# A change to a kernel

A Trainium2 kernel in raw Bass. Each change is traced through the code before it is run; then its result is given, and at the end why.

## The inputs

From the reference program:

~~~python
D_MODEL = 1024
BATCH = 1
SEQ = 512
DEPTH = 2
N_MIXERS = 2
Q_BLOCK = 128
NORM_EPS = 1e-6
FOX_HEADS = 16
FOX_HEAD_DIM = D_MODEL // FOX_HEADS
FOX_WIDTH = FOX_HEADS * FOX_HEAD_DIM
MLA_HEADS = 16
MLA_NOPE_DIM = 64
MLA_ROPE_DIM = 32
MLA_V_DIM = 64
MLA_Q_RANK = 384
MLA_KV_RANK = 256
ROPE_BASE = 10000.0
D_FF = 2816
CONV_WIDTH = 3
N_FOX_LAYERS = (DEPTH + 1) // 2
N_MLA_LAYERS = DEPTH // 2
kernel_name = 'hybrid_fox_mla_convffn_adaln'
_drawn_inputs = setup_inputs
def setup_inputs(seed: int = 0) -> dict:
    key = jax.random.key(seed)
    ks = jax.random.split(key, 20)
    D = D_MODEL
    nrm = jax.random.normal
    f32 = jnp.float32
    x = nrm(ks[0], (BATCH, SEQ, D), f32)
    c = nrm(ks[1], (BATCH, D), f32)
    ada_w = nrm(ks[2], (DEPTH, 2, D, 3 * D), f32) * D ** -0.5
    ada_b = 0.02 * nrm(ks[3], (DEPTH, 2, 3 * D), f32)
    fox_w_in = nrm(ks[4], (N_FOX_LAYERS, D, 3 * FOX_WIDTH + FOX_HEADS), f32) * D ** -0.5
    fox_w_in = fox_w_in.at[..., 3 * FOX_WIDTH:].multiply(0.1)
    fox_b_f = jnp.linspace(2.0, 6.0, FOX_HEADS, dtype=f32)[None, :] + 0.1 * nrm(ks[5], (N_FOX_LAYERS, FOX_HEADS), f32)
    fox_w_o = nrm(ks[6], (N_FOX_LAYERS, FOX_WIDTH, D), f32) * FOX_WIDTH ** -0.5
    mla_w_a = nrm(ks[7], (N_MLA_LAYERS, D, MLA_Q_RANK + MLA_KV_RANK + MLA_ROPE_DIM), f32) * D ** -0.5
    mla_g_q = 1.0 + 0.02 * nrm(ks[8], (N_MLA_LAYERS, MLA_Q_RANK), f32)
    mla_g_kv = 1.0 + 0.02 * nrm(ks[9], (N_MLA_LAYERS, MLA_KV_RANK), f32)
    mla_w_uq = nrm(ks[10], (N_MLA_LAYERS, MLA_Q_RANK, MLA_HEADS * (MLA_NOPE_DIM + MLA_ROPE_DIM)), f32) * MLA_Q_RANK ** -0.5
    mla_w_ukv = nrm(ks[11], (N_MLA_LAYERS, MLA_KV_RANK, MLA_HEADS * (MLA_NOPE_DIM + MLA_V_DIM)), f32) * MLA_KV_RANK ** -0.5
    mla_w_o = nrm(ks[12], (N_MLA_LAYERS, MLA_HEADS * MLA_V_DIM, D), f32) * (MLA_HEADS * MLA_V_DIM) ** -0.5
    ffn_w_in = nrm(ks[13], (DEPTH, D, 2 * D_FF), f32) * D ** -0.5
    ffn_conv_w = nrm(ks[14], (DEPTH, CONV_WIDTH, 2 * D_FF), f32) * CONV_WIDTH ** -0.5
    ffn_conv_b = 0.02 * nrm(ks[15], (DEPTH, 2 * D_FF), f32)
    ffn_w_out = nrm(ks[16], (DEPTH, D_FF, D), f32) * D_FF ** -0.5
    final_g = 1.0 + 0.02 * nrm(ks[17], (D,), f32)
    return {'x': x, 'c': c, 'ada_w': ada_w, 'ada_b': ada_b,
            'fox_w_in': fox_w_in, 'fox_b_f': fox_b_f, 'fox_w_o': fox_w_o,
            'mla_w_a': mla_w_a, 'mla_g_q': mla_g_q, 'mla_g_kv': mla_g_kv,
            'mla_w_uq': mla_w_uq, 'mla_w_ukv': mla_w_ukv, 'mla_w_o': mla_w_o,
            'ffn_w_in': ffn_w_in, 'ffn_conv_w': ffn_conv_w, 'ffn_conv_b': ffn_conv_b,
            'ffn_w_out': ffn_w_out, 'final_g': final_g}
def setup_inputs(seed=0):
    import zlib
    import numpy as np
    out = dict(_drawn_inputs(seed))
    spreads = {}
    factors = {'mla_g_q': 8.0, 'mla_g_kv': 8.0, 'ffn_conv_b': 3.645, 'final_g': 2.886}
    for name, (base, spread) in spreads.items():
        noise = np.random.default_rng([zlib.crc32(name.encode()), seed]).standard_normal(out[name].shape)
        drawn = base * np.exp(spread * noise) if base else spread * noise
        out[name] = jnp.asarray(drawn.astype(out[name].dtype))
    for name, factor in factors.items():
        out[name] = (out[name] * factor).astype(out[name].dtype)
    return out
~~~

## The kernel

This version passes the check below. Parts that the changes do not touch are left out, as marked.

~~~python
from contextlib import ExitStack
import numpy as np
import concourse.bass as bass
from concourse import mybir
F32 = mybir.dt.float32
F32R = mybir.dt.float32r
BF16 = mybir.dt.bfloat16
ALU = mybir.AluOpType
ACT = mybir.ActivationFunctionType
AX = mybir.AxisListType
P = 128
D = 1024
DT = D // P
S = 512
QB = S // P
HEADS = 16
HD = 64
PAIRS = HEADS // 2
ROPE = 32
MQ = HD + ROPE
QR, KVR = 384, 256
QRT, KVRT = QR // P, KVR // P
FF = 2816
FFT = FF // P
DOWN_K = (8, 7, 7)
# ... lines 26 to 28 left out
FOX_SCALE = float(HD) ** -0.5
MLA_SCALE = float(MQ) ** -0.5
MASKED = -1.0e30
C_FOX = 0
C_FOXO = C_FOX + 3 * PAIRS
C_UP0 = C_FOXO + DT
C_DOWN0 = C_UP0 + 2 * FFT
C_MA = C_DOWN0 + 3 * DT
C_KR = C_MA + QRT + KVRT
C_MLA = C_KR + 1
C_MLAO = C_MLA + 2 * HEADS
C_UP1 = C_MLAO + DT
# ... lines 41 to 48 stand in the diff
T_MA = T_DOWN0 + DT
T_KR = T_MA + QRT + KVRT
T_MLA = T_KR + 1
T_MLAO = T_MLA + 2 * HEADS
T_UP1 = T_MLAO + DT
T_DOWN1 = T_UP1 + 2 * FFT
T_UP, T_DOWN = (T_UP0, T_UP1), (T_DOWN0, T_DOWN1)
U_FOX, U_MLA = 0, HEADS * QB
FOX_TR = 2 * QB + 1
MLA_TR = QB + 1
R_FOX = 0
R_MLA = R_FOX + FOX_TR * PAIRS
# ... lines 61 to 67 left out
AW = 2 * D
GW = D // QB
GT = GW // P
GK = AW // D
BLOCKS = 4
BW = D // BLOCKS
BT = BW // P
GATE0 = DT // GK
A_LOADS = DT + DT // GK
NORM1_ADA = DT
UP_ADA = A_LOADS
UP_TILES = A_LOADS + DT // 2
NORM2_ADA = UP_ADA + UP_TILES
NORM5_ADA = NORM2_ADA + DT // 2
# ... lines 82 to 88 stand in the diff
                (1, 0): 2, (1, 2): 3, (1, 3): 4, (1, 5): 5, (2, 0): 6, (2, 2): 7, (2, 3): 8, (2, 5): 9}
V_C = 0
V_B = V_C + DT
V_GF = V_B + SUBS * MODT
V_GQ = V_GF + DT
# ... lines 94 to 108 left out
def build(nc, x, c, ada_w, ada_b, fox_w_in, fox_b_f, fox_w_o, mla_w_a, mla_g_q, mla_g_kv,
          mla_w_uq, mla_w_ukv, mla_w_o, ffn_w_in, ffn_conv_w, ffn_conv_b, ffn_w_out, final_g,
          rope, out):
    with ExitStack() as ctx:
        def sb(name, shape, dt):
            return ctx.enter_context(nc.sbuf_tensor(name, shape, dt))
        def sem(name):
            return ctx.enter_context(nc.semaphore(name))
        xT = sb("xT", [P, DT, S], F32)
        with nc.sbuf_tensor("first_ada", [P, DT * 2 * D], F32) as room:
            first_ada = room
        with nc.sbuf_tensor("below", [P, 2 * DT * S + FFT * S + DT * S], F32):
            with nc.sbuf_tensor("soft", [P, 10 * S], F32) as room:
                soft = room
# ... lines 123 to 131 left out
        ada_w_sb = sb("ada_w_sb", [P, 2, AW], F32)
        rows = sb("rows", [P, S + GW], F32)
        sel = sb("sel", [P, PAIRS, P], F32R)
        cum = sb("cum", [P, S], F32R)
        rope_sb = sb("rope_sb", [P, S], F32)
# ... lines 137 to 139 left out
        ones = sb("ones", [P, P], F32)
        inv_n = sb("inv_n", [P, 3], F32)
        cols = sb("cols", [P, V_ROWS], F32)
        conv = sb("conv", [P, 2, 4, 2 * FFT], F32)
# ... lines 144 to 147 left out
        bf_sb = sb("bf_sb", [HEADS, 1], F32)
# ... lines 149 to 156 left out
        PJ = [bank(f"pj{i}") for i in range(2)]
        SC = [bank(f"sc{i}") for i in range(2)]
        TR = [bank(f"tr{i}") for i in range(2)]
        OV = [bank(f"ov{i}") for i in range(2)]
# ... lines 161 to 177 left out
        f_wh = gh[:, (FFT - 2) * S:(FFT - 2) * S + DT * HEADS].rearrange("p (t n) -> p t n", n=HEADS)
        f_wl = gh[:, (FFT - 1) * S:(FFT - 1) * S + DT * HEADS].rearrange("p (t n) -> p t n", n=HEADS)
        def q32(par):
            return soft[:, (5 + 2 * par) * S:(6 + 2 * par) * S]
        def k32(par):
            return soft[:, (6 + 2 * par) * S:(7 + 2 * par) * S]
        def tr_half(bk):
            return TR[bk][:, 0:QB * HD].rearrange("p (k d) -> p k d", d=HD)
# ... lines 186 to 189 left out
        def rows_of(h):
            return slice(h * HD, (h + 1) * HD)
# ... lines 192 to 194 left out
            return FOX_TR * (u // 8) + fox_tr_at(u % 8)
        def pbank(w, par):
            return (T_FOX + 3 * par + w) % 2
        def ccol(l, tap, f):
            return conv[:, l, tap, f:f + 1] if isinstance(f, int) else conv[:, l, tap, bass.ds(f, 1)]
# ... lines 200 to 205 stand in the diff
            return isinstance(i, int) and i == 0
        def turned_unit(i, s):
            return None if first(i) and s < 2 else s - 2
        def took_p(r):
            return r - (r + 6) // FOX_TR
# ... lines 211 to 217 left out
        w_hi = sem("w_hi")
        w_lo = sem("w_lo")
        mm = sem("mm")
        ev_a = sem("ev_a")
        ev_d = sem("ev_d")
        vec_in = sem("vec_in")
        conv_in = sem("conv_in")
        rest_in = sem("rest_in")
        consts = sem("consts")
        pc = sem("pc")
        cols_t = sem("cols_t")
        cols_r = sem("cols_r")
        x_in = [sem(f"x_in{i}") for i in range(QB)]
        x_t = sem("x_t")
        x_e = sem("x_e")
        ada_in = [sem(f"ada_in{i}") for i in range(2)]
        ada_used = sem("ada_used")
# ... lines 235 to 266 left out
        fg_d = sem("fg_d")
        fg_a = sem("fg_a")
# ... lines 269 to 291 left out
        xs = [tmp[:, 2 * i:2 * i + 2, :].rearrange("p a s -> p (a s)") for i in range(2)] + \
             [ada_w_sb[:, 0, i * D:(i + 1) * D] for i in range(2)]
        stage = tmp[:, 4:6, :].rearrange("p a (j q) -> p (a j) q", q=P)
        first_w = first_ada[:, :].rearrange("p (b t s n) -> p b t s n", b=BLOCKS, t=DT, s=2)
        row_w = rows[:, 0:S]
        row_g = rows[:, S:S + GW]
# ... lines 298 to 307 stand in the diff
        def landed(n0, i, per):
            return slot_count(n0) if not per else i * (slot_count(n0 + per) - slot_count(n0)) + slot_count(n0)
        @block.sync
        def _(sp):
            vec = stage[:, 0, :]
            for src, r0, n in ((c.rearrange("b (t q) -> (b t) q", q=P), V_C, DT),
# ... lines 314 to 317 left out
                sp.dma_start(vec[r0:r0 + n, :], src).then_inc(vec_in, 16)
            for t in range(QB):
                sp.dma_start(xs[t], x[0, t * P:(t + 1) * P, :]).then_inc(x_in[t], 16)
            def slot_free(n):
# ... lines 322 to 327 stand in the diff
            fox = fox_w_in[0]
            for b in range(BLOCKS):
                for h in range(2):
                    k0 = h * (DT // 2)
                    for side in range(2):
                        c0 = side * D + b * BW
                        sp.dma_start(first_w[:, b, k0:k0 + DT // 2, side, :],
                                     ada_w[0, 0][k0 * P:(k0 + DT // 2) * P, c0:c0 + BW].rearrange(
                                         "(t p) n -> p t n", p=P)).then_inc(ada0_in[b], 16)
                if b == 1:
# ... lines 338 to 369 stand in the diff
                for j in range(6):
                    n = C_FOX + 6 * i + 6 + j
                    c0 = (j % 3) * D + (2 * i + 2 + j // 3) * P
                    slot_free(n)
                    load(n, DT, fox[:, c0:c0 + P])
                    if (i, j) in FOX_ADA_LOAD:
                        ada_load(FOX_ADA_LOAD[i, j])
            def dense(base, src):
                with sp.Fori(0, DT // 2) as i:
                    for j in range(2):
                        slot_free(i * 2 + (base + j))
                        load(base + j, DT, src[:, bass.ds(i * (2 * P) + j * P, P)])
            def mlp(l):
                def up(i, j):
                    slot_free(i * 2 + (C_UP[l] + j))
                    load(C_UP[l] + j, DT, ffn_w_in[l][:, bass.ds(i * P + j * FF, P)])
                bubble = NORM5_ADA if l else NORM1_ADA
                for n in range(4):
                    up(n // 2, n % 2)
                    if n >= 2:
                        ada_load(bubble + n)
# ... lines 391 to 401 left out
                with sp.Fori(0, DT // 2) as i:
                    for j in range(6):
                        k0 = sum(DOWN_K[:j % 3]) * P
# ... lines 405 to 435 left out
            for f in range(2):
                for t in range(QB):
                    sp.wait_ge(fin_e, QB * f + t + 1)
                    sp.dma_start(out[0, t * P:(t + 1) * P, f * S:(f + 1) * S], xs[t][:, f * S:(f + 1) * S]
                                 ).then_inc(out_s, 16)
            sp.wait_ge(out_s, 16 * 2 * QB)
        @block.gpsimd
        def _(pool):
            pool.memset(ident[:, :], 0.0).then_inc(pc, 1)
            pool.memset(ones[:, :], 1.0).then_inc(consts, 1)
# ... lines 446 to 448 left out
            pool.wait_ge(pc, 1)
# ... lines 450 to 452 left out
            for t in (ident_b[:, :], mask_b[:, :], flags, cum[:, :].bitcast(F32)):
                pool.memset(t, 0.0).then_inc(pc, 1)
            pool.wait_ge(pc, 5)
            pool.affine_select(out=ident_b[:, :], in_=ident_b[:, :], compare_op=ALU.not_equal, fill=1.0,
                               base=0, pattern=[[-1, P]], channel_multiplier=1).then_inc(pc, 1)
            pool.affine_select(out=mask_b[:, :], in_=mask_b[:, :], compare_op=ALU.is_ge, fill=MASKED,
                               base=0, pattern=[[-1, P]], channel_multiplier=1).then_inc(pc, 1)
            for part, row0 in enumerate((0, 32, HD + 1, HD + 33)):
                pool.wait_ge(pc, 7 + part)
                pool.affine_select(out=sel[:, :, :], in_=flags, compare_op=ALU.not_equal, fill=1.0,
                                   base=-row0, pattern=[[-2, PAIRS], [0, P]], channel_multiplier=1
                                   ).then_inc(pc, 1)
            pool.wait_ge(kr, 2)
            for row0 in (HD, MQ):
                pool.tensor_copy(k32(1)[row0:row0 + ROPE, :], k32(0)[HD:MQ, :]).then_inc(kr_twin, 1)
        @block.scalar
        def _(act):
            def split(n0, i=0, per=0):
                kt = chunk_k(n0)
                n = i * per + n0
                act.wait_ge(raw_in[n0 % 2], landed(n0, i, per))
                if per or n0 >= 2:
                    act.wait_ge(mm, n - 1)
                act.activation(wh[:, n0 % 2, 0:kt, :], raw[:, n0 % 2, 0:kt, :], ACT.Copy).then_inc(w_hi, 1)
            def norm(n):
                act.activation(early[:, n:n + 1], eps[:, 0:1], ACT.Sqrt)
                act.wait_ge(mean, n + 1)
                act.activation(stat[:, 0, :], OV[0][:, 0:QB], ACT.Sqrt, bias=eps[:, 0:1]).then_inc(dev, 1)
# ... lines 481 to 484 left out
            def high(k, kt):
                act.wait_ge(pre, DT * k + kt + 1)
                act.activation(hh[:, kt, :], hpre[kt % 2], ACT.Identity, bias=mod[:, k, kt:kt + 1]).then_inc(h_hi, 1)
            def block_take(b):
# ... lines 489 to 491 left out
                act.activation(block_row_sb(b), block_psum(b), ACT.Copy).then_inc(block_sb, 1)
            act.wait_ge(cols_t, 1)
            act.activation(cols[:, :], TR[0][:, 0:V_ROWS], ACT.Copy).then_inc(cols_r, 1)
            act.wait_ge(cols_r, 1)
            act.activation(csil[:, :], cols[:, V_C:V_C + DT], ACT.Silu).then_inc(sil, 1)
            for t in range(QB):
                for f in range(2):
                    act.wait_ge(x_t, 2 * t + f + 1)
# ... lines 500 to 510 left out
            act.activation(f_wh[:, :, :], f_raw[:, :, :], ACT.Copy).then_inc(f_hi, 1)
            split(C_FOX)
# ... lines 513 to 519 left out
            act.wait_ge(block_ok, 3)
            high(0, 4)
            high(0, 5)
            block_take(3)
            act.wait_ge(block_ok, 4)
# ... lines 525 to 540 stand in the diff
                               ).then_inc(ev_a, 1)
            def fox_k(n, par):
                act.wait_ge(mm, n + 1)
                act.activation(k_tile(gh, par), PJ[pbank(1, par)][:, :], ACT.Copy).then_inc(ev_a, 1)
# ... lines 545 to 558 stand in the diff
            def gate_rows(k):
                act.wait_ge(ada_used, A_LOADS * k + GATE0)
                act.activation(row_g, (SC[1] if k else OV[1])[:, 0:GW], ACT.Copy).then_inc(gate_sb, 1)
            def exp(u, unit, b):
                nc_ = (b + 1) * P
                act.wait_ge(nmax_s, unit + 1)
                act.activation(prob[u % 4][:, 0:nc_], SC[u % 2][:, 0:nc_], ACT.Exp,
                               bias=nmax[:, u % 8:u % 8 + 1], accum_out=rsum[:, u % 8:u % 8 + 1]
                               ).then_inc(expd, 1)
            def turned(h, b, r, bk):
                act.wait_ge(tr_r, r + 1)
                act.activation(pt32(h, b), TR[bk][:, 0:(b + 1) * P].rearrange("p (k q) -> p k q", q=P), ACT.Copy
                               ).then_inc(p_out, 1)
            def pair_take(t, done=0):
                act.wait_ge(pv, t * 2 + (2 * done + 2))
                act.activation(tile(gh, t), OV[0][:, :], ACT.Copy).then_inc(o_hi, 1)
            def fox_step(i, w, fill, nxt):
                j, d = divmod(w, 4)
                R = i * (2 * FOX_TR) + R_FOX
                n0 = C_FOX + 3 * (j + 1)
# ... lines 579 to 595 left out
            def split_after(n0, i, per, nxt):
                act.wait_ge(mm, i * per + (n0 + 1))
# ... lines 598 to 613 left out
            def latents_hi(n, done):
                for j in range(n):
                    act.wait_ge(cn_pre, done + j + 1)
                    act.activation(ckv_tile(gh, j) if n == KVRT else hh[:, j, :],
                                   tmp[:, QRT + j if n == KVRT else j, :], ACT.Copy).then_inc(cn_hi, 1)
            def residual(m, tile0, norm_n, j):
                act.wait_ge(ev_d, tile0 + 1)
                act.wait_ge(ssq_s, m + SSQ_END[norm_n - 1])
                src = xT[:, m, :] if isinstance(m, int) else xT[:, bass.ds(m, 1), :]
                act.activation(sqb[j % 2], src, ACT.Square).then_inc(ev_a, 1)
# ... lines 624 to 635 left out
            def mlp(l, norm_n):
                C, T = C_UP[l], T_UP[l]
                def pair(i, par, nxt):
                    m = i * 2 + par
                    for side, y in ((0, tmp[:, par, :]), (1, tmp[:, 2 + par, :])):
# ... lines 641 to 643 left out
                        act.activation(y, PJ[(T + j) % 2][:, :], ACT.Identity, bias=ccol(l, 3, f),
                                       scale=ccol(l, 2, f)).then_inc(ev_a, 1)
                    act.wait_ge(ev_d, i * 4 + (T + 2 * par + 1))
# ... lines 647 to 662 left out
                C, T = C_DOWN[l], T_DOWN[l]
                def down(i, nxt):
                    for j in range(6):
# ... lines 666 to 668 left out
                        if nxt is not None and C + nxt + j + 2 >= C_END:
                            act.wait_ge(mm, C + nxt + j + 1)
# ... lines 671 to 684 left out
            for j in range(QRT + KVRT):
                act.wait_ge(mm, C_MA + j + 1)
# ... lines 687 to 704 left out
            def mla_take_v(n_kv):
                act.wait_ge(mm, n_kv + 1)
                act.activation(vT[0:HD, :], PJ[(T_MLA + 1) % 2][HD:P, :], ACT.Copy).then_inc(ev_a, 1)
# ... lines 708 to 745 left out
            for f in range(2):
                for t in range(QB):
                    act.wait_ge(fin_t, QB * f + t + 1)
                    act.activation(xs[t][:, f * S:(f + 1) * S], SC[t % 2][:, :], ACT.Copy).then_inc(fin_e, 1)
        @block.vector
        def _(dve):
            def f32(ap):
                return ap.bitcast(F32)
            def split(n0, i=0, per=0):
                kt = chunk_k(n0)
                dve.wait_ge(w_hi, i * per + (n0 + 1))
                dve.tensor_tensor(wl[:, n0 % 2, 0:kt, :], raw[:, n0 % 2, 0:kt, :],
                                  f32(wh[:, n0 % 2, 0:kt, :]), ALU.subtract).then_inc(w_lo, 1)
# ... lines 759 to 780 left out
            def norm(n):
# ... lines 782 to 786 left out
                for b in range(QB):
                    ins = dve.tensor_scalar(diag[:, b * P:(b + 1) * P], ident[:, :], stat[:, 1, b:b + 1],
                                            None, ALU.mult)
                ins.then_inc(diag_s, 1)
            def block_shift_scale(b):
                both = mod[:, 0, 0:2 * DT].rearrange("p (s t) -> p s t", s=2)[:, :, b * BT:(b + 1) * BT]
                dve.wait_ge(block_cols, b + 1)
                dve.tensor_tensor(both, block_turned(b).rearrange("p (s t) -> p s t", s=2),
                                  cols[:, V_B:V_B + 2 * DT].rearrange("p (s t) -> p s t", s=2)[:, :, b * BT:(b + 1) * BT],
                                  ALU.add).then_inc(block_pre, 1)
                scale = mod[:, 0, DT + b * BT:DT + (b + 1) * BT]
                dve.wait_ge(block_pre, b + 1)
                dve.tensor_scalar(scale, scale, 1.0, None, ALU.add).then_inc(block_ok, 1)
            def modulated(k, norm_n):
# ... lines 801 to 808 left out
                for kt in range(DT):
# ... lines 810 to 818 left out
                    dve.scalar_tensor_tensor(out=hpre[kt % 2], in0=xT[:, kt, :],
                                             scalar=mod[:, k, DT + kt:DT + kt + 1], in1=OV[1][:, :],
                                             op0=ALU.mult, op1=ALU.mult).then_inc(pre, 1)
# ... lines 822 to 825 left out
            for kt in range(DT):
                dve.wait_ge(sq, kt + 1)
                dve.wait_ge(ssq_s, kt + 1)
                dve.tensor_tensor(ssq[:, :], ssq[:, :], sqb[kt % 2], ALU.add).then_inc(ssq_s, 1)
            norm(0)
            dve.wait_ge(consts, 6)
            dve.tensor_tensor(pick[:, :], ident[:, 0:P:HD], ident[:, HD // 2:P:HD], ALU.add).then_inc(pick_ok, 1)
            block_shift_scale(0)
            dve.wait_ge(f_hi, 1)
            dve.tensor_tensor(f_wl[:, :, :], f_raw[:, :, :], f32(f_wh[:, :, :]), ALU.subtract).then_inc(f_lo, 1)
            split(C_FOX)
            modulated(0, 0)
# ... lines 838 to 858 stand in the diff
                                         in1=f32(q_tile(gh, par)), op0=ALU.mult, op1=ALU.subtract
                                         ).then_inc(ev_d, 1)
            def fox_k(n_tile, par):
                dve.wait_ge(ev_a, n_tile + 1)
                dve.tensor_tensor(k_tile(gl, par), PJ[pbank(1, par)][:, :], f32(k_tile(gh, par)), ALU.subtract
                                  ).then_inc(ev_d, 1)
# ... lines 865 to 874 stand in the diff
                dve.tensor_reduce(nmax[:, u % 8:u % 8 + 1], SC[u % 2][:, 0:nc_], AX.X, ALU.max, negate=True
                                  ).then_inc(nmax_s, 1)
            def normalise(u, unit, b):
                nc_ = (b + 1) * P
# ... lines 879 to 882 left out
                dve.tensor_scalar(prob[u % 4][:, 0:nc_], prob[u % 4][:, 0:nc_], rinv[:, c], None,
                                  ALU.mult).then_inc(pn, 1)
            def pair_take(t, done=0):
                dve.wait_ge(o_hi, t + (done + 1))
                dve.tensor_tensor(tile(gl, t), OV[0][:, :], f32(tile(gh, t)), ALU.subtract).then_inc(o_lo, 1)
            def fox_step(i, w, fill, nxt):
                j, d = divmod(w, 4)
                R = i * (2 * FOX_TR) + R_FOX
                n0 = C_FOX + 3 * (j + 1)
                t0 = i * 6 + (T_FOX + 3 * (j + 1))
# ... lines 893 to 897 left out
                if w < 8 and d == 1:
                    dve.wait_ge(tr_r, R + (FOX_TR * j + 3))
                    dve.tensor_copy(v32, TR[FOX_TR * j % 2][:, :]).then_inc(v_out, 1)
# ... lines 901 to 921 left out
            def residual(m, j, tile_n, bk, k, norm_n):
                g = mod[:, k, 2 * DT + m:2 * DT + m + 1] if isinstance(m, int) else \
                    mod[:, k, bass.ds(m + 2 * DT, 1)]
                dve.scalar_tensor_tensor(out=xtile(m), in0=PJ[bk][:, :], scalar=g, in1=xtile(m),
                                         op0=ALU.mult, op1=ALU.add).then_inc(ev_d, 1)
                dve.wait_ge(ev_a, tile_n + 1)
                dve.wait_ge(ssq_s, m + (SSQ_END[norm_n - 1] + 1))
                dve.tensor_tensor(ssq[:, :], ssq[:, :], sqb[j % 2], ALU.add).then_inc(ssq_s, 1)
            def dense(C, T, k, norm_n):
                def step(i, j, nxt):
                    if nxt is None or j == 0:
                        split_after(C + j, i, 2, nxt)
                    dve.wait_ge(mm, i * 2 + (C + j + 1))
# ... lines 935 to 943 left out
            def mlp(l, k, norm_n):
                C, T = C_UP[l], T_UP[l]
                def pair(i, par, nxt):
                    m = i * 2 + par
                    yg, yv = tmp[:, par, :], tmp[:, 2 + par, :]
                    for side, y in ((0, yg), (1, yv)):
# ... lines 950 to 953 left out
                        dve.wait_ge(ev_a, i * 4 + (T + j + 1))
                        dve.scalar_tensor_tensor(out=y[:, 1:S], in0=bk[:, 0:S - 1], scalar=ccol(l, 1, f),
                                                 in1=y[:, 1:S], op0=ALU.mult, op1=ALU.add).then_inc(tap, 1)
                        dve.wait_ge(tap, i * 4 + (2 * FFT * l + j + 1))
                        dve.scalar_tensor_tensor(out=y[:, 2:S], in0=bk[:, 0:S - 2], scalar=ccol(l, 0, f),
                                                 in1=y[:, 2:S], op0=ALU.mult, op1=ALU.add).then_inc(ev_d, 1)
                    dve.wait_ge(silu_s, m + (FFT * l + 1))
                    dve.wait_ge(ev_d, i * 4 + (T + 2 * par + 2))
                    dve.tensor_tensor(tile(gh, m), yg, yv, ALU.mult).then_inc(g_hi, 1)
                    dve.wait_ge(g_hi, m + (FFT * l + 1))
                    dve.tensor_tensor(yv, yg, yv, ALU.mult).then_inc(gate_s, 1)
                    dve.wait_ge(gate_s, m + (FFT * l + 1))
                    dve.tensor_tensor(tile(gl, m), yv, f32(tile(gh, m)), ALU.subtract).then_inc(g_lo, 1)
# ... lines 967 to 978 left out
                C, T = C_DOWN[l], T_DOWN[l]
# ... lines 980 to 982 left out
                def down(i, nxt):
                    for j in range(6):
# ... lines 985 to 987 left out
                        if j % 3 == 2:
                            dve.wait_ge(mm, i * 6 + (C + j + 1))
# ... lines 990 to 998 left out
            dense(C_FOXO, T_FOXO, 0, 1)
            shift_scale(1)
            norm(1)
            modulated(1, 1)
            mlp(0, 1, 2)
# ... lines 1004 to 1009 stand in the diff
                dve.wait_ge(rb, norm_n + 1)
                for j in range(n):
                    dve.scalar_tensor_tensor(out=tmp[:, first_ + j, :], in0=tmp[:, first_ + j, :],
                                             scalar=cols[:, gcol + j:gcol + j + 1], in1=OV[1][:, :],
                                             op0=ALU.mult, op1=ALU.mult).then_inc(cn_pre, 1)
            def latents_lo(n, done):
                first_ = QRT if n == KVRT else 0
                for j in range(n):
                    to, hi = (ckv_tile(gl, j), ckv_tile(gh, j)) if n == KVRT else (hl[:, j, :], hh[:, j, :])
                    dve.wait_ge(cn_hi, done + j + 1)
                    dve.tensor_tensor(to, tmp[:, first_ + j, :], f32(hi), ALU.subtract).then_inc(cn_lo, 1)
            for j in range(QRT + KVRT):
                bk = PJ[(T_MA + j) % 2]
                split(C_MA + j + 2)
                dve.wait_ge(ev_a, T_MA + j + 1)
                dve.tensor_copy(tmp[:, QRT + j if j < KVRT else j - KVRT, :], bk[:, :]).then_inc(ev_d, 1)
# ... lines 1026 to 1029 left out
                dve.tensor_tensor(ssq[:, :], ssq[:, :], tmp[:, 5, :], ALU.add).then_inc(ssq_s, 1)
                if j == KVRT:
                    norm(N_CKV)
                if j == KVRT + 1:
                    dve.wait_ge(ev_d, T_MA + KVRT)
# ... lines 1035 to 1039 left out
            dve.wait_ge(mm, C_KR + 1)
            dve.wait_ge(ssq_s, SSQ_END[N_CQ])
            dve.tensor_tensor(kt[0:ROPE, :], bk[HD:MQ, :], rope_sb[HD:MQ, :], ALU.mult).then_inc(kr, 1)
            dve.tensor_tensor(rope_sb[0:ROPE, :], bk[MQ:P, :], rope_sb[MQ:P, :], ALU.mult).then_inc(ev_d, 1)
            dve.wait_ge(ev_d, T_KR + 1)
            latents_pre(QRT, N_CQ, V_GQ)
            dve.wait_ge(kr, 1)
            dve.tensor_tensor(k32(0)[HD:MQ, :], kt[0:ROPE, :], rope_sb[0:ROPE, :], ALU.add).then_inc(kr, 1)
            latents_lo(QRT, KVRT)
            split(C_KR + 2)
            def mla_rotate(n_q, par):
                dve.wait_ge(mm, n_q + 1)
                dve.scalar_tensor_tensor(out=q32(par)[HD:P, :], in0=PJ[T_MLA % 2][HD:P, :], scalar=MLA_SCALE,
                                         in1=rope_sb[HD:P, :], op0=ALU.mult, op1=ALU.mult).then_inc(ev_d, 1)
            def mla_take_k(n_kv, par):
                dve.wait_ge(mm, n_kv + 1)
                dve.tensor_copy(k32(par)[0:HD, :], PJ[(T_MLA + 1) % 2][0:HD, :]).then_inc(ev_d, 1)
# ... lines 1057 to 1096 left out
            for kt in range(DT):
                dve.scalar_tensor_tensor(out=xT[:, kt, :], in0=xT[:, kt, :],
                                         scalar=cols[:, V_GF + kt:V_GF + kt + 1], in1=OV[1][:, :],
                                         op0=ALU.mult, op1=ALU.mult).then_inc(fin, 1)
        @block.tensor
        def _(pe):
            def product(n0, i, per, j0, j1, rh, rl, bank_, start=True, stop=True):
# ... lines 1104 to 1108 left out
                for j in range(j0, min(j1, 3 * kts)):
                    kt, term = divmod(j, 3)
                    ins = pe.matmul(bank_[:, :], (wl if term == 2 else wh)[:, s, kt, :],
                                    (rl if term == 1 else rh)(kt),
                                    start=start and j == 0, stop=stop and j == 3 * kts - 1)
                    if j == 3 * kts - 1:
                        ins.then_inc(mm, 1)
            def bank_free(tile_n):
                if not isinstance(tile_n, int) or tile_n >= 2:
                    pe.wait_ge(ev_a, tile_n - 1)
                    pe.wait_ge(ev_d, tile_n - 1)
# ... lines 1120 to 1134 left out
            def norm(n, col):
                pe.wait_ge(ssq_s, SSQ_END[n])
                for b in range(QB):
                    ins = pe.matmul(OV[0][:, b:b + 1], ssq[:, b * P:(b + 1) * P], inv_n[:, col:col + 1],
                                    start=True, stop=True)
                ins.then_inc(mean, 1)
# ... lines 1141 to 1147 left out
            def spread(n):
                pe.wait_ge(diag_s, n + 1)
                pe.matmul(OV[1][:, :], ones[:, :], diag[:, :], start=True, stop=True).then_inc(rb, 1)
            def ada_part(n):
                k, g = divmod(n, A_LOADS)
                w = ada_w_sb[:, n % 2, :]
                to = SC[0] if k else OV[1]
# ... lines 1155 to 1157 left out
                pe.wait_ge(ada_in[n % 2], 16 * ((n + GATE0) // 2 + 1))
                if g < DT:
                    for i in range(QB):
                        ins = pe.matmul(to[32 * i:32 * i + 1, :], csil[:, g:g + 1], w[:, i * S:(i + 1) * S],
                                        start=g == 0, stop=g == DT - 1)
                else:
                    for t in range(GK):
                        kt = (g - DT) * GK + t
                        for i in range(QB):
                            ins = pe.matmul(gate_to[32 * i:32 * i + 1, 0:GW], csil[:, kt:kt + 1],
                                            w[:, t * D + i * GW:t * D + (i + 1) * GW],
                                            start=kt == 0, stop=kt == DT - 1)
                ins.then_inc(ada_used, 1)
            def turn_row(row, n, c0):
                for j in range(n):
                    ins = pe.matmul(TR[0][:, c0 + QB * j:c0 + QB * (j + 1)], row[:, j * P:(j + 1) * P],
# ... lines 1174 to 1187 left out
            pe.transpose(TR[0][:, 0:V_ROWS], stage[0:V_ROWS, 0, :], ident[0:V_ROWS, 0:V_ROWS]).then_inc(cols_t, 1)
            for t in range(QB):
                pe.wait_ge(x_in[t], 16)
                for f in range(2):
                    if t:
                        pe.wait_ge(x_e, 2 * t + f - 1)
                    for q in range(4):
                        kt = 4 * f + q
                        ins = pe.transpose(SC[f][:, q * P:(q + 1) * P], xs[t][:, kt * P:(kt + 1) * P],
                                           ident[:, :])
                    ins.then_inc(x_t, 1)
            def block_rows(b):
# ... lines 1200 to 1202 left out
                for kt in range(0, DT, 2):
                    for side in range(2):
                        for odd in range(2):
                            at = 32 * (2 * side + odd)
                            ins = pe.matmul(block_psum(b)[at:at + 1, :], csil[:, kt + odd:kt + odd + 1],
                                            first_w[:, b, kt + odd, side, :], start=kt == 0, stop=kt == DT - 2)
                ins.then_inc(block_row, 1)
            def turn_block(b):
                pe.wait_ge(block_sb, b + 1)
                if b >= 2:
                    pe.wait_ge(block_pre, b - 1)
                for j in range(BT):
                    ins = pe.matmul(block_turned(b)[:, j:j + BT + 1:BT], block_row_sb(b)[:, j * P:(j + 1) * P], pick[:, :],
                                    start=True, stop=True)
# ... lines 1217 to 1223 stand in the diff
                    ins.then_inc(f_mm, 1)
            def q_product(kt):
                product(C_FOX, 0, 0, 3 * kt, 3 * kt + 3, h_h, h_l, PJ[T_FOX % 2])
            def taps():
                pe.wait_ge(conv_in, 16 * 8)
                for j in range(8):
                    ins = pe.transpose(TR[1][:, j * 2 * FFT:(j + 1) * 2 * FFT],
                                       taps_in[0:2 * FFT, j, :], ident[0:2 * FFT, 0:2 * FFT])
                ins.then_inc(cols_t, 1)
            pe.wait_ge(sil, 1)
            pe.wait_ge(x_e, 2 * QB)
            block_rows(0)
            norm(0, 0)
            block_rows(1)
            spread(0)
# ... lines 1239 to 1245 stand in the diff
            for kt in range(DT // 2):
                pe.wait_ge(h_lo, kt + 1)
                f_product(kt)
                if kt == 1:
                    turn_block(2)
# ... lines 1251 to 1257 left out
                    turn_block(3)
                    q_product(kt - 1)
                    q_product(kt)
            for kt in range(DT - 2, DT):
                q_product(kt)
# ... lines 1263 to 1268 stand in the diff
                nc_ = (b + 1) * P
                sc = SC[u % 2][:, 0:nc_]
                pe_wait_used(unit)
                q = slice(b * P, (b + 1) * P)
                pe.matmul(sc, q32(par)[:, q], k32(par)[:, 0:nc_], start=True, stop=False)
                pe.matmul(SC[u % 2][:, b * P:nc_], ident_b[:, :], mask_b[:, :], start=False, stop=True
                          ).then_inc(score, 1)
            def pair_scores(unit, pair, par, b):
# ... lines 1277 to 1280 left out
                for term in range(3):
                    for h in range(2):
                        pe.matmul(SC[h][:, 0:nc_], q_tile(gl if term == 2 else gh, par)[rows_of(h), q],
                                  k_tile(gl if term == 1 else gh, par)[rows_of(h), 0:nc_],
                                  start=term == 0, stop=False)
                for h in range(2):
                    pe.matmul(SC[h][:, 0:nc_], sel[rows_of(h), pair, :], cum[rows_of(h), 0:nc_], start=False, stop=False)
# ... lines 1288 to 1292 left out
            def turn(u, unit, r, bk, h, b):
                pe.wait_ge(pn, unit + 1)
                for kb in range(b + 1):
                    ins = pe.transpose(TR[bk][:, kb * P:(kb + 1) * P] if h == 0 else
                                       TR[bk][:, (b - kb) * P:(b - kb + 1) * P],
                                       prob[u % 4][:, kb * P:(kb + 1) * P], ident[:, :])
                ins.then_inc(tr_r, 1)
# ... lines 1300 to 1311 left out
            def pair_weighted(t, each, done_p=0, done_v=0):
                pe.wait_ge(p_out, t * 8 + (done_p + 8))
                pe.wait_ge(v_out, t * each + (done_v + each))
                for kb in range(QB):
                    for h in range(2):
                        o = pt_off(h, kb, kb)
                        ins = pe.matmul(OV[0][rows_of(h), kb * P:S],
                                        v32_half(h)[:, kb, :],
                                        soft[:, o:o + S - kb * P], start=kb == 0, stop=kb == QB - 1)
                        if kb == QB - 1:
                            ins.then_inc(pv, 1)
# ... lines 1323 to 1327 left out
            def out_fill(C, T, done, each, lo, hi):
                for n in range(lo, min(hi, EARLY[C])):
                    j, at = divmod(n, 3 * (DT - 1))
                    if at == 0:
                        bank_free(T + j)
                    if at % 3 == 0:
                        pe.wait_ge(o_lo, done + each * (at // 3 + 1))
                    product(C + j, 0, 0, at, at + 1, g_h, g_l, PJ[(T + j) % 2])
            def fox_fill(i, j, a, e):
                n0 = C_FOX + 3 * (j + 1)
                for w in range(3):
# ... lines 1339 to 1343 left out
                    product(n0 + w, i, 6, lo - 24 * w, hi - 24 * w, h_h, h_l, PJ[pbank(w, 1 - j)])
            def fox_step(i, w, fill, early):
                j, d = divmod(w, 4)
                R = i * (2 * FOX_TR) + R_FOX
                t0 = i * 6 + (T_FOX + 3 * (j + 1))
                if w < 8:
                    if d == 0:
                        pe.wait_ge(ev_d, t0 - 1)
# ... lines 1352 to 1354 left out
                if early is not None:
                    out_fill(C_FOXO, T_FOXO, 0, 1, LAST_FILL[early], LAST_FILL[early + 1])
# ... lines 1357 to 1360 left out
                if fill:
                    fox_fill(i, j, 18 * d + 9, 18 * d + 18)
                if (i, w) in FOX_ADA:
                    ada_part(FOX_ADA[i, w])
                if early is not None:
# ... lines 1366 to 1371 stand in the diff
                    for q in range(QB):
                        ins = pe.transpose(TR[FOX_TR * j % 2][:, q * P:(q + 1) * P],
                                           vT[:, q * P:(q + 1) * P], ident[:, :])
                    ins.then_inc(tr_r, 1)
            last = PAIRS // 2 - 1
# ... lines 1377 to 1381 left out
            def dense(C, T, heads_done):
                pe.wait_ge(o_lo, heads_done)
                for j, a in enumerate((3 * (DT - 1), EARLY[C] - 3 * (DT - 1))):
                    product(C + j, 0, 0, a, 3 * DT, g_h, g_l, PJ[(T + j) % 2])
                with pe.Fori(1, DT // 2) as i:
                    for j in range(2):
                        bank_free(i * 2 + (T + j))
                        product(C + j, i, 2, 0, 3 * DT, g_h, g_l, PJ[(T + j) % 2])
            def mlp(l):
# ... lines 1391 to 1411 left out
                with pe.Fori(0, DT // 2) as i:
                    for j in range(6):
                        k0 = sum(DOWN_K[:j % 3])
                        if j % 3 == 0:
                            bank_free(i * 2 + (T_DOWN[l] + j // 3))
                        pe.wait_ge(g_lo, FFT * l + k0 + DOWN_K[j % 3])
# ... lines 1418 to 1454 left out
            pe.wait_ge(ev_a, T_KR + 1)
            def mla_step(t, s, fill):
# ... lines 1457 to 1468 left out
                if s < 8:
                    if b == 0:
                        pe.wait_ge(ev_d, t0)
# ... lines 1472 to 1479 left out
                if s < 8 and b == 2:
                    for q in range(QB):
                        ins = pe.transpose(TR[(R_MLA + MLA_TR * j + 1) % 2][:, q * HD:(q + 1) * HD],
                                           vT[0:HD, q * P:(q + 1) * P], ident[0:HD, 0:HD])
                    ins.then_inc(tr_r, 1)
# ... lines 1485 to 1499 left out
            for f in range(2):
                pe.wait_ge(fin, 4 * (f + 1))
                for t in range(QB):
                    if 4 * f + t >= 2:
                        pe.wait_ge(fin_e, 4 * f + t - 1)
                    for q in range(4):
                        ins = pe.transpose(SC[t % 2][:, q * P:(q + 1) * P], xT[:, 4 * f + q, t * P:(t + 1) * P],
# ... lines 1507 to 1529 left out
~~~

## The check

Each version is built for the chip and then run in the instruction-level simulator with its race detector on. The run must end, and the outputs must be finite and agree with the reference within bounds. A version can fail by a data race, a semaphore race, a deadlock, NaN or inf, wrong values, a read of memory that it has not written, or a refusal by the build. The simulator fills memory that was never written with NaN and refuses most reads of bytes that still belong to an earlier tile.

## Change 1, to the kernel above

~~~diff
--- before.py
+++ after.py
@@ -41,8 +41,7 @@
 C_DOWN1 = C_UP1 + 2 * FFT
 C_END = C_DOWN1 + 3 * DT
 C_UP, C_DOWN = (C_UP0, C_UP1), (C_DOWN0, C_DOWN1)
-T_F = 0
-T_FOX = 1
+T_FOX = 0
 T_FOXO = T_FOX + 3 * PAIRS
 T_UP0 = T_FOXO + DT
 T_DOWN0 = T_UP0 + 2 * FFT
@@ -82,7 +81,7 @@
 AFTER_SCALE = {1: 2}
 AFTER_GATE = {0: 1, 2: 2}
 UP_FLAT = UP_TILES // 4
-LAST_FILL = (0, 5, 9, 13, 17, 21, 26, 30, 34, 38, 42)
+LAST_FILL = (0, 4, 8, 11, 14, 17, 20, 22, 24, 26, 28, 42)
 FOX_ADA = {(0, 1): -4, (0, 2): -3, (0, 3): -2, (0, 4): -1,
            (1, 1): 0, (1, 3): 1, (1, 5): 2, (1, 7): 3, (2, 1): 4, (2, 3): 5, (2, 5): 6, (2, 7): 7}
 FOX_ADA_LOAD = {(0, 0): -2, (0, 1): -1, (0, 2): 0, (0, 3): 1,
@@ -200,6 +199,7 @@
         prob = [tmp[:, 0, :], tmp[:, 1, :], tmp[:, 5, :], diag[:, :]]
         vT = tmp[:, 2, :]
         fga = [tmp[0:HEADS, i, :] for i in range(6)]
+        F_PSUM = OV[0]
         hpre = [tmp[:, 2 + i, :] for i in range(2)]
         sqb = [tmp[:, i, :] for i in range(2)]
         def first(i):
@@ -298,10 +298,10 @@
         def block_psum(b):
             return SC[b % 2][:, 0:BW]
         def block_turned(b):
-            return (TR, OV)[b % 2][0][:, 0:2 * BT]
+            return TR[b % 2][:, 0:2 * BT]
         def block_row_sb(b):
             return rows[:, (b % 2) * BW:(b % 2 + 1) * BW]
-        taps_in = ada_w_sb[:, 1, 0:8 * P].rearrange("p (j q) -> p j q", q=P)
+        taps_in = soft[:, S:S + 8 * P].rearrange("p (j q) -> p j q", q=P)
         def gate_load(n):
             return n % A_LOADS >= DT
         block = ctx.enter_context(nc.Block())
@@ -322,6 +322,18 @@
                 if not isinstance(n, int) or n >= 2:
                     sp.wait_ge(w_hi, n - 1)
                     sp.wait_ge(w_lo, n - 1)
+            def ada_load(n):
+                k, g = divmod(n, A_LOADS)
+                w = ada_w[(k + 1) // 2, (k + 1) % 2]
+                if n >= 2 - GATE0:
+                    sp.wait_ge(ada_used, n + (GATE0 - 1))
+                if g < DT:
+                    to, src = ada_w_sb[:, n % 2, :], w[g * P:(g + 1) * P, 0:2 * D]
+                else:
+                    k0 = (g - DT) * GK * P
+                    to = ada_w_sb[:, n % 2, :].rearrange("p (t n) -> p t n", n=D)
+                    src = w[k0:k0 + GK * P, 2 * D:3 * D].rearrange("(t p) n -> p t n", p=P)
+                sp.dma_start(to, src).then_inc(ada_in[n % 2], 16)
             def load(n0, kt, src, c0=0, c1=P):
                 sp.dma_start(raw[:, n0 % 2, 0:kt, c0:c1], src.rearrange("(t p) n -> p t n", p=P)
                              ).then_inc(raw_in[n0 % 2], 16)
@@ -338,32 +350,21 @@
                     sp.dma_start(f_raw[:, :, :], fox[:, 3 * D:3 * D + HEADS].rearrange("(t p) n -> p t n", p=P)
                                  ).then_inc(f_in, 16)
                     load(C_FOX, DT, fox[:, 0:P])
-                    for l in range(2):
-                        for j in range(3):
-                            sp.dma_start(taps_in[0:2 * FFT, 4 * l + j, :],
-                                         ffn_conv_w[l, j].rearrange("(t q) -> t q", q=P)).then_inc(conv_in, 16)
-                        sp.dma_start(taps_in[0:2 * FFT, 4 * l + 3, :],
-                                     ffn_conv_b[l].rearrange("(t q) -> t q", q=P)).then_inc(conv_in, 16)
             load(C_FOX + 1, DT, fox[:, D:D + P])
             sp.dma_start(bf_sb[:, :], fox_b_f.rearrange("l h -> h l")).then_inc(rest_in, 16)
+            sp.wait_ge(x_t, 2 * QB)
+            ada_load(-GATE0)
+            slot_free(C_FOX + 2)
+            load(C_FOX + 2, DT, fox[:, 2 * D:2 * D + P])
+            for l in range(2):
+                for j in range(3):
+                    sp.dma_start(taps_in[0:2 * FFT, 4 * l + j, :],
+                                 ffn_conv_w[l, j].rearrange("(t q) -> t q", q=P)).then_inc(conv_in, 16)
+                sp.dma_start(taps_in[0:2 * FFT, 4 * l + 3, :],
+                             ffn_conv_b[l].rearrange("(t q) -> t q", q=P)).then_inc(conv_in, 16)
+            ada_load(1 - GATE0)
             sp.dma_start(rope_sb[HD:P, :], rope).then_inc(rest_in, 16)
-            def ada_load(n):
-                k, g = divmod(n, A_LOADS)
-                w = ada_w[(k + 1) // 2, (k + 1) % 2]
-                if n >= 2 - GATE0:
-                    sp.wait_ge(ada_used, n + (GATE0 - 1))
-                if g < DT:
-                    to, src = ada_w_sb[:, n % 2, :], w[g * P:(g + 1) * P, 0:2 * D]
-                else:
-                    k0 = (g - DT) * GK * P
-                    to = ada_w_sb[:, n % 2, :].rearrange("p (t n) -> p t n", n=D)
-                    src = w[k0:k0 + GK * P, 2 * D:3 * D].rearrange("(t p) n -> p t n", p=P)
-                sp.dma_start(to, src).then_inc(ada_in[n % 2], 16)
-            sp.wait_ge(x_t, 2 * QB)
-            sp.wait_ge(cols_t, 2)
-            for n in range(2):
-                ada_load(n - GATE0)
-            for j in range(2, 6):
+            for j in range(3, 6):
                 slot_free(C_FOX + j)
                 load(C_FOX + j, DT, fox[:, (j % 3) * D + (j // 3) * P:(j % 3) * D + (j // 3 + 1) * P])
             for i in range((PAIRS - 2) // 2):
@@ -525,16 +526,8 @@
             high(0, 6)
             high(0, 7)
             split(C_FOX + 1)
-            act.wait_ge(cols_t, 2)
-            act.activation(conv[:, :, :, :], TR[1][:, 0:16 * FFT], ACT.Copy).then_inc(cols_r, 1)
-            act.wait_ge(ev_d, T_F + 1)
-            act.activation(fga[2], fga[0], ACT.Abs).then_inc(ev_a, 1)
-            act.wait_ge(mm, C_FOX + 1)
-            split(C_FOX + 2)
-            act.wait_ge(ev_a, T_F + 1)
-            act.activation(fga[3], fga[2], ACT.Exp, scale=-1.0).then_inc(fg_a, 1)
-            act.wait_ge(fg_a, 1)
-            act.activation(fga[4], fga[3], ACT.Ln, bias=ones[0:HEADS, 0:1]).then_inc(fg_a, 1)
+            act.wait_ge(fg_d, 2)
+            act.activation(fga[2], fga[0], ACT.Abs).then_inc(fg_a, 1)
             def fox_q(n, par):
                 act.wait_ge(mm, n + 1)
                 act.activation(q_tile(gh, par), PJ[pbank(0, par)][:, :], ACT.Copy, scale=FOX_SCALE
@@ -545,14 +538,22 @@
             def fox_v(n, par):
                 act.wait_ge(mm, n + 1)
                 act.activation(vT[:, 0:S // 2], PJ[pbank(2, par)][:, 0:S // 2], ACT.Copy).then_inc(ev_a, 1)
-            for j, take in enumerate((fox_q, fox_k)):
-                if j:
-                    act.wait_ge(mm, C_FOX + j + 1)
-                    split(C_FOX + j + 2)
-                take(C_FOX + j, 0)
-                act.wait_ge(fg_d, 5 + j)
+            act.wait_ge(mm, C_FOX + 1)
+            split(C_FOX + 2)
+            fox_q(C_FOX, 0)
+            act.wait_ge(fg_a, 1)
+            act.activation(fga[3], fga[2], ACT.Exp, scale=-1.0).then_inc(fg_a, 1)
+            act.wait_ge(fg_a, 2)
+            act.activation(fga[4], fga[3], ACT.Ln, bias=ones[0:HEADS, 0:1]).then_inc(fg_a, 1)
+            act.wait_ge(mm, C_FOX + 2)
+            split(C_FOX + 3)
+            fox_k(C_FOX + 1, 0)
+            for j in range(2):
+                act.wait_ge(fg_d, 6 + j)
                 act.activation(cum[HD + 32 * j:HD + 32 * j + HEADS, :],
                                cum[32 * j:32 * j + HEADS, :].bitcast(F32), ACT.Copy).then_inc(cum_ok, 1)
+            act.wait_ge(cols_t, 2)
+            act.activation(conv[:, :, :, :], TR[1][:, 0:16 * FFT], ACT.Copy).then_inc(cols_r, 1)
             def mod_rows(k):
                 act.wait_ge(ada_used, A_LOADS * (k - 1) + (DT + GATE0))
                 act.activation(row_w, (OV[1] if k == 1 else SC[0])[:, :], ACT.Copy).then_inc(row_sb, 1)
@@ -838,21 +839,10 @@
             split(C_FOX + 1)
             dve.memset(fga[5], 1.0).then_inc(fg_d, 1)
             dve.wait_ge(f_mm, 1)
-            dve.wait_ge(rest_in, 32)
-            dve.tensor_scalar(fga[0], PJ[T_F % 2][0:HEADS, :], bf_sb[:, 0:1], None, ALU.add).then_inc(ev_d, 1)
-            dve.wait_ge(ev_d, T_F + 1)
+            dve.wait_ge(rest_in, 16)
+            dve.tensor_scalar(fga[0], F_PSUM[0:HEADS, :], bf_sb[:, 0:1], None, ALU.add).then_inc(fg_d, 1)
+            dve.wait_ge(fg_d, 2)
             dve.tensor_scalar(fga[1], fga[0], 0.0, None, ALU.min).then_inc(fg_d, 1)
-            split(C_FOX + 2)
-            dve.wait_ge(fg_d, 2)
-            dve.wait_ge(fg_a, 2)
-            dve.tensor_tensor(fga[4], fga[4], fga[1], ALU.subtract).then_inc(fg_d, 1)
-            dve.wait_ge(fg_d, 3)
-            dve.tensor_tensor_scan(fga[0], fga[5], fga[4], 0.0, ALU.mult, ALU.add).then_inc(fg_d, 1)
-            dve.wait_ge(fg_d, 4)
-            dve.wait_ge(pc, 11)
-            dve.tensor_copy(cum[0:HEADS, :], fga[0]).then_inc(fg_d, 1)
-            dve.wait_ge(fg_d, 5)
-            dve.tensor_tensor(cum[32:32 + HEADS, :], fga[0], f32(cum[0:HEADS, :]), ALU.subtract).then_inc(fg_d, 1)
             def fox_q(n_tile, par):
                 dve.wait_ge(ev_a, n_tile + 1)
                 dve.scalar_tensor_tensor(out=q_tile(gl, par), in0=PJ[pbank(0, par)][:, :], scalar=FOX_SCALE,
@@ -865,10 +855,20 @@
             def fox_v(n_tile, par):
                 dve.wait_ge(ev_a, n_tile + 1)
                 dve.tensor_copy(vT[:, S // 2:S], PJ[pbank(2, par)][:, S // 2:S]).then_inc(ev_d, 1)
-            for j, take in enumerate((fox_q, fox_k)):
-                if j:
-                    split(C_FOX + j + 2)
-                take(T_FOX + j, 0)
+            split(C_FOX + 2)
+            fox_q(T_FOX, 0)
+            dve.wait_ge(fg_d, 3)
+            dve.wait_ge(fg_a, 3)
+            dve.tensor_tensor(fga[4], fga[4], fga[1], ALU.subtract).then_inc(fg_d, 1)
+            dve.wait_ge(fg_d, 4)
+            dve.tensor_tensor_scan(fga[0], fga[5], fga[4], 0.0, ALU.mult, ALU.add).then_inc(fg_d, 1)
+            dve.wait_ge(fg_d, 5)
+            dve.wait_ge(pc, 11)
+            dve.tensor_copy(cum[0:HEADS, :], fga[0]).then_inc(fg_d, 1)
+            dve.wait_ge(fg_d, 6)
+            dve.tensor_tensor(cum[32:32 + HEADS, :], fga[0], f32(cum[0:HEADS, :]), ALU.subtract).then_inc(fg_d, 1)
+            split(C_FOX + 3)
+            fox_k(T_FOX + 1, 0)
             def maximum(u, unit, b):
                 nc_ = (b + 1) * P
                 dve.wait_ge(score, unit + 1)
@@ -1004,6 +1004,7 @@
             norm(2)
             modulated(2, 2)
             s0 = SSQ_END[N_CKV - 1]
+            dve.wait_ge(rest_in, 32)
             dve.memset(ssq[:, :], 0.0).then_inc(ssq_s, 1)
             def latents_pre(n, norm_n, gcol):
                 first_ = QRT if n == KVRT else 0
@@ -1217,7 +1218,7 @@
                 ins.then_inc(block_cols, 1)
             def f_product(kt):
                 for term in range(3):
-                    ins = pe.matmul(PJ[T_F % 2][0:HEADS, :], (f_wl if term == 2 else f_wh)[:, kt, :],
+                    ins = pe.matmul(F_PSUM[0:HEADS, :], (f_wl if term == 2 else f_wh)[:, kt, :],
                                     (h_l if term == 1 else h_h)(kt), start=kt == 0 and term == 0,
                                     stop=kt == DT - 1 and term == 2)
                 if kt == DT - 1:
@@ -1239,7 +1240,6 @@
             pe.wait_ge(pick_ok, 1)
             turn_block(0)
             turn_block(1)
-            taps()
             block_rows(2)
             pe.wait_ge(f_hi, 1)
             pe.wait_ge(f_lo, 1)
@@ -1263,6 +1263,7 @@
             for j in range(1, 3):
                 bank_free(T_FOX + j)
                 product(C_FOX + j, 0, 0, 0, 3 * DT, h_h, h_l, PJ[(T_FOX + j) % 2])
+            taps()
             pe.wait_ge(cum_ok, 2)
             pe.wait_ge(pc, 11)
             def scores(u, unit, par, b):
@@ -1366,6 +1367,8 @@
                     out_fill(C_FOXO, T_FOXO, 0, 1, LAST_FILL[early + 1], LAST_FILL[early + 2])
                 if d == 0 and (w or not first(i)):
                     pair_weighted(i * 2 + j - 1, 1)
+                if w == 8:
+                    out_fill(C_FOXO, T_FOXO, 0, 1, LAST_FILL[10], LAST_FILL[11])
                 if w < 8 and d == 1:
                     pe.wait_ge(ev_d, t0)
                     fox_free(R + (FOX_TR * j + 2))
~~~

### Trace

1. Hunks in order.
 - `T_F` is removed and `T_FOX = 0`: every tile number drops by one, so PJ parity flips.
 - `LAST_FILL` has 12 entries, and a new fill follows at `w == 8`.
 - `F_PSUM = OV[0]`: the forget-gate product leaves PJ.
 - `block_turned`: odd blocks go from OV[0] to TR[1].
 - `taps_in`: from `ada_w_sb` slot 1 to soft columns 512..1535.
 - SP: `ada_load` is defined earlier and the loads are reordered; `cols_t >= 2` is dropped; rope goes last of this group.
 - ACT and DVE: the gate chain is renumbered on `fg_d`/`fg_a`, q is taken first, and the conv copy comes after cum.
 - DVE: `rest_in` 32 becomes 16, and 32 is waited for before MLA.
 - PE: `f_product` writes `F_PSUM`; `taps()` runs after the three products.

2. Tile numbers. `fox_q` increments `ev_a` and `ev_d` to 1 and is tile 0. DVE waits `ev_a >= n_tile + 1` = 1. The former tile 0 gave one `ev_d` (the add) and one `ev_a` (Abs); both now go to `fg_d`/`fg_a`, so the counts match the shift. `bank_free(1)` needs no wait. `bank_free(2)` waits for 1 and 1, q's evacuation, before PJ[0] is reused. Bank names come from `T_FOX`, `T_MLA` and so on, on both sides. The numbering is consistent.

3. Gate counts. `fg_d`: memset 1, add 2, min 3, subtract 4, scan 5, high copy 6, low part 7. ACT waits 2 for Abs, then 6 and 7 for the two cum copies. `fg_a`: Abs 1, Exp 2, Ln 3; DVE waits 3 before the subtract. The scan overwrites `fga[0]` only after Ln, hence after Abs read it. Each count names one instruction of one engine.

4. Can the chain lock? ACT's `mm >= 1` comes from q, whose weights are split already. ACT splits chunk 2, takes q, does Exp and Ln, then waits `mm >= 2`. PE's chunk 1 needs no free bank. DVE splits chunk 2, takes q at `ev_a >= 1`, and waits `fg_a >= 3`, which ACT reaches without DVE's later work. Chunk 3's load waits `w_hi >= 2` and `w_lo >= 2`, chunk 1's splits. No cycle appears.

5. OV[0]. `norm(0, 0)` writes four columns and ACT's Sqrt reads them. `f_product(0)` waits `h_lo >= 1`, downstream of that normalisation. The gate add reads OV[0] after `f_mm >= 1`. The next printed writer, `pair_weighted`, follows PE's `cum_ok >= 2`, downstream of the add. DVE reads a single PSUM tensor, which is legal. Do the blocks still share this bank? No: the odd ones moved to TR[1].

6. TR[1]. Block 1 is read into `mod`; block 3 waits `block_pre >= 2`. Taps overwrite TR[1] after the q product, which needs all of h and therefore block 3's read. Taps fill 352 of 512 columns. ACT's conv copy sits before every `exp` in ACT's program. Does the first `turn` into TR[1] collide with it? It waits `pn`, which depends on an exp behind that copy. The Trainium skill gives ScalarE's queue as strict FIFO, so the copy lies ahead of the exp that releases the turn.

7. `taps_in`. Soft is placed beyond the 23552-float `below`, and `first_ada` is 16384 floats from the same start, so those two do not overlap. Columns 512..1535 fall below `q32` and `k32`, which start at 5S = 2560. Softmax's `soft` writes come after `taps()` through scores and `pn`. Where `flags` and `f_raw` lie is left out. PE waits `conv_in` 128, all eight DMAs. Only rows 0..43 are loaded, and only `taps_in[0:2 * FFT, j, :]` is read.

8. `ada_load`. With `GK = 2`, `GATE0 = 4`. n = -4 goes to slot 0, where `xs[2]` and `xs[3]` lie; `sp.wait_ge(x_t, 2 * QB)` closes that. n = -3 goes to slot 1, which taps no longer use, so dropping `cols_t >= 2` loses nothing. n = -2 waits `ada_used >= 1`, as before. The definition precedes its first call.

9. `LAST_FILL`. The new entries do not exceed the old ones through index 10 (28 against 42), so fills come no earlier; 28..41 run at `w == 8`. n = 41 gives j = 1, at = 20 and needs no `o_lo` beyond that for at = 18, which is 7: pair 6, whose product was issued at w = 4. `dense` starts chunk 1 at `EARLY[C]` less 21. The calling lines that give `early` are left out; the printed parts fit.

10. `rest_in`. It has two increments of 16, from different DMAs: `sp.dma_start(bf_sb[:, :], ...).then_inc(rest_in, 16)` and, later, `sp.dma_start(rope_sb[HD:P, :], rope).then_inc(rest_in, 16)`. Before, the reader waited 32, which only both could meet. Now `dve.wait_ge(rest_in, 16)` stands before the read of `bf_sb[:, 0:1]`. Can rope meet it alone?

11. Is rope's issue ordered after that wait? Between the two DMAs, SP waits `x_t >= 8` and `slot_free(C_FOX + 2)`, which is `w_hi >= 1` and `w_lo >= 1`. `w_lo` 1 comes from DVE's `split(C_FOX)`, before `modulated(0, 0)` and before the `rest_in` wait. The taps carry no SP wait, and `ada_load(1 - GATE0)` has none, since -3 is less than -2. So rope may be in flight while DVE waits, and nothing shows that bf landed first.

12. Does the shared queue order them? The Trainium skill's DMA page says completion is not FIFO per issuing engine, and that two DMAs in flight on one semaphore can fill each other's count. So 16 can be reached by a mixture, with `bf_sb` not landed. Contrast `x_in`, with one semaphore per tile, and `conv_in`, waited for in full. The later `dve.wait_ge(rest_in, 32)` protects rope only. Program distance makes bf very likely to land first, so the values may be right; the ambiguity stands on any timing.

13. Weighing. Counts, banks and buffers close on the printed lines. The one open place is `rest_in >= 16`, which two unordered increments can meet. The race on `bf_sb` is its consequence, and the semaphore ambiguity is met first. The forecast is a semaphore race, with some chance that the detector takes same-queue DMA increments as ordered.

Verdict before the run: it fails with a semaphore race (chance of passing: 32 in 100).

### Result

The version failed with a semaphore race.

~~~text
SemaphoreRace: DVE (I-2384) waits for semaphore $109 rest_in >= 16, which can be met by SP (I-80) (incremented it to 16) and also by SP (I-95) (incremented it to 32): on hardware the wait may pass after either.
~~~

## Trying a fix

Steps 10 to 12 found it: DVE's I-2384 is the `rest_in >= 16` wait, SP's I-80 the `bf_sb` load and I-95 the rope load. Rope's increment must follow bf's; an SP wait at its issue supplies that and leaves every count unchanged.

~~~diff
--- before.py
+++ after.py
@@ -364,4 +364,5 @@
                              ffn_conv_b[l].rearrange("(t q) -> t q", q=P)).then_inc(conv_in, 16)
             ada_load(1 - GATE0)
+            sp.wait_ge(rest_in, 16)
             sp.dma_start(rope_sb[HD:P, :], rope).then_inc(rest_in, 16)
             for j in range(3, 6):
~~~

SP now issues rope only after the `bf_sb` load has raised `rest_in` to 16, so the rope increment is ordered after the one that DVE's wait counts. SP's own wait can be met by that load alone, which depends on nothing later, so no lock arises. The value 32 still means both have landed. The remaining risk is a second fault, such as the new place of `taps_in` against buffers on left-out lines. Chance of passing: 85 in 100.

The patched version passed the check.

The pass, in the simulator and not run on a chip, confirms that the wait on SP cures the race. It gives up the overlap of the bias and rope loads: SP issues rope, and the loads behind it, only once `bf_sb` has landed. "Rope's increment must follow bf's" is too strong: it would also be safe ordered after DVE's wait. No run tested the bank, taps or fill hunks alone.

## Why change 1 failed

The detector's rule decides: an increment that a wait for at least a count did not count is safe if ordered after that wait or after the increments counted; this one had neither order. Before the change, `dve.wait_ge(rest_in, 32)` asked for both loads in full. The Trainium skill's DMA page lets loads in flight on one semaphore fill each other's count. A chip could therefore read a stale `bf_sb`, though the distance between the issues makes that unlikely; not run.

The trace in hindsight. Steps 10 to 12 decided it, and they hold. Step 7 left `flags` and `f_raw` open, and step 9 the calling lines that give `early`; both rested on left-out lines. The patched version keeps the bank, taps and fill changes and passed, which settles those doubts for the simulator only.

To carry over. Where a wait for at least a count does not count every increment of its semaphore, check that each increment left out is ordered after that wait or after the increments it counts; for DMAs, issue order on one queue does not supply that order.
